# A change to a kernel

A Trainium2 kernel in Tile. Each change is traced through the code before it is run; then its result is given, and at the end why.

## The inputs

From the reference program:

~~~python
D_MODEL = 1024
BATCH = 1
SEQ = 256
DEPTH = 2
HEAD_DIM = 64
N_DIFF_HEADS = 4
DIFF_QK_WIDTH = N_DIFF_HEADS * 2 * HEAD_DIM
DIFF_V_WIDTH = N_DIFF_HEADS * 2 * HEAD_DIM
N_DIL_HEADS = 8
DIL_WIDTH = N_DIL_HEADS * HEAD_DIM
MIX_WIDTH = DIFF_V_WIDTH + DIL_WIDTH
PROJ_WIDTH = 2 * DIFF_QK_WIDTH + DIFF_V_WIDTH + 3 * DIL_WIDTH
DIL_PATTERNS = ((128, 1), (512, 4), (2048, 16))
Q_BLOCK = 128
D_FF = 2816
ROPE_THETA = 10000.0
EPS = 1e-6
SUBLN_EPS = 1e-5
LAMBDA_STD = 0.1
NEG_INF = -1e30
kernel_name = 'hybrid_diffattn_dilated_macaron'
_drawn_inputs = setup_inputs
def setup_inputs(seed: int = 0) -> dict:
    key = jax.random.key(seed)
    ks = jax.random.split(key, 24)
    f32 = jnp.float32
    def nrm(k, shape, scale):
        return jax.random.normal(k, shape, f32) * scale
    def gain(k, shape):
        return 1.0 + 0.02 * jax.random.normal(k, shape, f32)
    return {
        'x': jax.random.normal(ks[0], (BATCH, SEQ, D_MODEL), f32),
        'positions': jnp.arange(SEQ, dtype=jnp.int32),
        'ffn1_norm': gain(ks[1], (DEPTH, D_MODEL)),
        'ffn1_gate': nrm(ks[2], (DEPTH, D_MODEL, D_FF), D_MODEL ** -0.5),
        'ffn1_up': nrm(ks[3], (DEPTH, D_MODEL, D_FF), D_MODEL ** -0.5),
        'ffn1_down': nrm(ks[4], (DEPTH, D_FF, D_MODEL), D_FF ** -0.5),
        'mix_norm': gain(ks[5], (DEPTH, D_MODEL)),
        'w_in': nrm(ks[6], (DEPTH, D_MODEL, PROJ_WIDTH), D_MODEL ** -0.5),
        'lambda_q1': nrm(ks[7], (DEPTH, HEAD_DIM), LAMBDA_STD),
        'lambda_k1': nrm(ks[8], (DEPTH, HEAD_DIM), LAMBDA_STD),
        'lambda_q2': nrm(ks[9], (DEPTH, HEAD_DIM), LAMBDA_STD),
        'lambda_k2': nrm(ks[10], (DEPTH, HEAD_DIM), LAMBDA_STD),
        'subln_gain': gain(ks[11], (DEPTH, 2 * HEAD_DIM)),
        'dil_gain': gain(ks[12], (DEPTH, DIL_WIDTH)),
        'w_out': nrm(ks[13], (DEPTH, MIX_WIDTH, D_MODEL), MIX_WIDTH ** -0.5),
        'ffn2_norm': gain(ks[14], (DEPTH, D_MODEL)),
        'ffn2_gate': nrm(ks[15], (DEPTH, D_MODEL, D_FF), D_MODEL ** -0.5),
        'ffn2_up': nrm(ks[16], (DEPTH, D_MODEL, D_FF), D_MODEL ** -0.5),
        'ffn2_down': nrm(ks[17], (DEPTH, D_FF, D_MODEL), D_FF ** -0.5),
        'final_norm': gain(ks[18], (D_MODEL,)),
    }
def setup_inputs(seed=0):
    import zlib
    import numpy as np
    out = dict(_drawn_inputs(seed))
    spreads = {}
    factors = {'ffn1_norm': 4.203,
     'lambda_q2': 5.68,
     'subln_gain': 19.28,
     'dil_gain': 16.077,
     'ffn2_norm': 6.978,
     'final_norm': 8.395}
    for name, (base, spread) in spreads.items():
        noise = np.random.default_rng([zlib.crc32(name.encode()), seed]).standard_normal(out[name].shape)
        drawn = base * np.exp(spread * noise) if base else spread * noise
        out[name] = __import__('jax').numpy.asarray(drawn.astype(out[name].dtype))
    for name, factor in factors.items():
        out[name] = (out[name] * factor).astype(out[name].dtype)
    return out
~~~

## The kernel

This version passes the check below. Parts that the changes do not touch are left out, as marked.

~~~python
import math
from contextlib import ExitStack
import numpy as np
import concourse.bass as bass
import concourse.tile as tile
from concourse import mybir
from concourse.masks import make_identity
from concourse._compat import with_exitstack
F32 = mybir.dt.float32
F32R = mybir.dt.float32r
BF16 = mybir.dt.bfloat16
I32 = mybir.dt.int32
AF = mybir.ActivationFunctionType
ALU = mybir.AluOpType
AX = mybir.AxisListType
PSUM = bass.MemoryType.PSUM
P = 128
D = 1024
S = 256
DEPTH = 2
DFF = 2816
HD = 64
NH_DIFF = 4
NH_DIL = 8
PROJ = 3072
KD = D // P
KF = DFF // P
NT = S // P
THETA = 10000.0
EPS = 1e-6
SUBLN_EPS = 1e-5
NEG = -1e30
DIL_PATTERNS = ((128, 1), (512, 4), (2048, 16))
MAGIC = float(1.5 * 2**23)
GU = 256
ROOMS = (("A", 4), ("C", 4), ("F", 2), ("G", 1), ("H", 1), ("B", 4), ("D", 4), ("E", 2))
HK = KF // 2
DOWN = [(0, 2)] + [(k, 4) for k in range(2, KF, 4)]
def _two_pi_parts():
    parts, rest = [], 2.0 * math.pi
    for n in (9, 21, 33, 45):
        c = math.floor(rest * 2.0**n) / 2.0**n
        parts.append(c)
        rest -= c
    return parts
WARM, X1, X2, X3 = 3, 3, 8, 13
CHUNKS = (("dil", "q"), ("dil", "k"), ("dif", "q"), ("dif", "k"), ("dil", "v"), ("dif", "v"))
STEPS = [(0, d, k) for k0 in (0, 4) for d in range(4) for k in (k0, k0 + 2)]
STEPS += [(c, d, k) for c in range(1, 4) for d in range(4) for k in range(0, KD, 2)]
STEPS += [(c, t, k) for c in range(4, 6) for t in range(NT) for k in range(KD)]
PLAN = {
    8: "tick",
    10: "norm",
    11: "tick tick,p copy,0,0,v swap,0,0",
    13: "tick,p",
    14: "tick,p",
    16: "table",
    17: "tick,p",
    18: "rope,0,0,p",
    19: "copy,0,1,v swap,0,1 copy,0,2 copy,0,3,v",
    21: "swap,0,2",
    22: "tick,p rope,0,1 tick,p rope,0,2,q",
    23: "copy,1,0,v swap,0,3 rope,0,3 swap,1,0",
    27: "copy,1,1",
    29: "tick",
    32: "swap,1,1 rope,1,0,q copy,1,2",
    33: "rope,1,1,p swap,1,2 copy,1,3 rope,1,2",
    36: "score,dil,1,0",
    37: "swap,1,3 rope,1,3",
    38: "copy,2,0,v",
    39: "tick,p",
    40: "exp,dil,1,0,0 exp,dil,1,1,0 tick,p tick,p tick,p score,dil,1,1 exp,dil,1,0,1 exp,dil,1,1,1 turnp,dil,1,0",
    41: "copy,2,1,v",
    42: "score,dil,0,0 exp,dil,0,0,0",
    43: "swap,2,0 tick rope,2,0",
    44: "exp,dil,0,1,0",
    45: "swap,2,1",
    46: "copy,2,2 turnp,dil,1,1",
    48: "turnp,dil,1,2,v tick,p",
    49: "copy,2,3,v swap,2,2 swap,2,3",
    50: "turnp,dil,0,0 turnp,dil,0,1",
    51: "tick,p",
    52: "rope,2,1 rope,2,2,p rope,2,3,q",
    55: "copy,3,0",
    56: "tick",
    57: "tick",
    60: "swap,3,0",
    61: "rope,3,0,q",
    62: "copy,3,1,v swap,3,1 rope,3,1",
    63: "tick,p",
    64: "turnp,dil,1,3 copy,3,2,v swap,3,2 score,dif,1,0 copy,3,3,v",
    65: "rope,3,2,p exp,dif,1,0,0",
    67: "swap,3,3 rope,3,3,p tick,p tick,p",
    68: "exp,dif,1,1,0 score,dif,1,1 exp,dif,1,0,1",
    70: "exp,dif,1,1,1 differ,1",
    71: "tick",
    72: "value,4,0 score,dif,0,0",
    74: "exp,dif,0,0,0",
    75: "exp,dif,0,1,0 differ,0",
    79: "avdil,0,0 tick",
    81: "value,4,1",
    82: "tick,p",
    83: "avdil,0,1 turnp,dif,1,0,v tick",
    84: "tick",
    85: "ndil,0",
    86: "avdil,1,0 turnp,dif,0,0",
    87: "avdil,1,1 value,5,0 merge,dil,0",
    88: "avdif,0",
    89: "ndil,1 ndif,0",
    91: "merge,dil,1",
    95: "value,5,1 turnp,dif,1,1,v merge,dif,0 avdif,1",
    96: "ndif,1",
    97: "tick,p",
    98: "merge,dif,1 tick,p",
    103: "tick",
    108: "tick tick,p tick",
}
@with_exitstack
def trunk_kernel(ctx: ExitStack, tc: tile.TileContext, a: dict, out: bass.AP):
    nc = tc.nc
    V, A, T, G = nc.vector, nc.scalar, nc.tensor, nc.gpsimd
    cpool = ctx.enter_context(tc.tile_pool(name="cpool", bufs=1))
    wpool = ctx.enter_context(tc.tile_pool(name="wpool", bufs=1))
    spool = ctx.enter_context(tc.tile_pool(name="spool", bufs=2))
    big = ctx.enter_context(tc.tile_pool(name="big", bufs=1))
    pp = ctx.enter_context(tc.tile_pool(name="pp", bufs=1, space=PSUM))
    def acc(name):
        return pp.tile([P, 512], F32, tag="acc", name=name, bufs=4)
    def trb(name):
        return pp.tile([P, 512], F32, tag="tr", name=name, bufs=2)
    def scb(name):
        return pp.tile([P, 512], F32, tag="sc", name=name, bufs=2)
    def room(tag, shape, dt, name):
        return big.tile([P, *shape], dt, tag=f"room{tag}", name=name)
    ENGINE, COPY = {"v": V, "p": G}, {"a": A.copy, "v": V.tensor_copy}
    ORDERED = {mybir.EngineType.PE, mybir.EngineType.DVE, mybir.EngineType.Activation}
    region = []
    def ordered(on):
        if on:
            region.append(tc.manual_schedule(engines=ORDERED))
            region[-1].__enter__()
        else:
            region.pop().__exit__(None, None, None)
    ident = cpool.tile([P, P], F32, tag="ident", name="ident")
    make_identity(nc, ident)
    xt = cpool.tile([P, NT, D], F32, tag="xt", name="xt")
    x = cpool.tile([P, KD, S], F32, tag="x", name="x")
    expo = cpool.tile([P, 4], F32, tag="expo", name="expo")
    V.memset(expo, -0.5)
    euler = cpool.tile([P, 2 * DEPTH], F32, tag="euler", name="euler")
    V.memset(euler, float(np.float32(math.e)))
    ones = cpool.tile([P, P], F32, tag="ones", name="ones")
# ... lines 153 to 155 left out
    for _ in range(WARM):
        T.matmul(warm[:, :P], ones, ones, start=True, stop=True)
    gains = cpool.tile([P, 6 * KD], F32, tag="gains", name="gains")
    stream = []
    for l in range(DEPTH):
        def ffn_w(gate, up, down, rows):
            for c in range(DFF // GU):
                for kh in range(2):
                    stream.append(("gu", (gate, up), l, c, kh))
            if rows:
                for kp in range(HK):
                    stream.append(("row", down, l, kp))
            else:
                for hf in range(2):
                    for k, n in DOWN:
                        stream.append(("half", down, l, hf, k, n))
# ... lines 172 to 179 left out
    split, raws = [], []
    state = {"loaded": 0, "taken": 0, "freed": 0}
    def load(between=None):
        i = state["loaded"]
        state["loaded"] += 1
        s = stream[i]
        raw = wpool.tile([P, 2048], F32, tag="raw", name=f"raw{i}", bufs=3)
        n = 2048
        if s[0] == "gu":
            (gate, up), l, c, kh = s[1:]
            r3 = raw.rearrange("p (k c) -> p k c", c=512)
            for k, nk in ((0, 1), (1, 1), (2, 2)) if i == 0 else ((0, 2), (2, 2)) if i == 1 else ((0, 4),):
                if between:
                    between()
                for j, w in enumerate((gate, up)):
                    nc.sync.dma_start(
                        r3[:, k:k + nk, j * GU:(j + 1) * GU],
                        a[w][l, kh * 512 + k * P:kh * 512 + (k + nk) * P, c * GU:(c + 1) * GU].rearrange(
                            "(k p) c -> p k c", p=P),
                    )
        elif s[0] == "col":
            w, l, c, kh = s[1:]
            nc.sync.dma_start(
                raw.rearrange("p (k c) -> p k c", c=512),
                a[w][l, kh * 512:(kh + 1) * 512, c * 512:(c + 1) * 512].rearrange("(k p) c -> p k c", p=P),
            )
        elif s[0] == "half":
            w, l, hf, k, nk = s[1:]
            n = nk * 512
            nc.sync.dma_start(
                raw[:, :n].rearrange("p (k c) -> p k c", c=512),
                a[w][l, k * P:(k + nk) * P, hf * 512:(hf + 1) * 512].rearrange("(k p) c -> p k c", p=P),
            )
        else:
            w, l, kp = s[1:]
            nc.sync.dma_start(
                raw.rearrange("p (k c) -> p k c", c=D),
                a[w][l, kp * 256:(kp + 1) * 256, :].rearrange("(k p) c -> p k c", p=P),
            )
        raws.extend((raw[:, h * 1024:(h + 1) * 1024], f"{i}{h}") for h in range(n // 1024))
    def split_next(parts=1, low="v"):
        while not raws:
            load()
        raw, name = raws.pop(0)
        hi = wpool.tile([P, 1024], F32R, tag="hi", name=f"hi{name}", bufs=8)
        lo = wpool.tile([P, 1024], F32R, tag="lo", name=f"lo{name}", bufs=8)
        split.append((hi, lo))
        out = []
        for p in range(parts):
            sl = slice(p * 1024 // parts, (p + 1) * 1024 // parts)
            out.append(lambda sl=sl: A.copy(hi[:, sl], raw[:, sl]))
            out.append(lambda sl=sl: ENGINE[low].tensor_sub(lo[:, sl], raw[:, sl], hi[:, sl].bitcast(F32)))
        return out
    total = sum(s[5] // 2 if s[0] == "half" else 2 for s in stream)
    def take(n):
        while len(split) < state["taken"] + n:
            for f in split_next():
                f()
        state["taken"] += n
        return split[state["taken"] - n:state["taken"]]
    def free(n):
        state["freed"] += n
    def tick(n, low="v"):
        got = []
        while len(got) < n and len(split) < min(state["freed"] + 8, total):
            got.append(split_next(low=low))
        return got
    def ticks(n, low="v"):
        for one in tick(n, low):
            for f in one:
                f()
    def mm3(ps, xh, xl, wh, wl, start, stop):
        T.matmul(ps, xh, wh, start=start, stop=False)
        T.matmul(ps, xh, wl, start=False, stop=False)
        T.matmul(ps, xl, wh, start=False, stop=stop)
    def rstd_of(ss, n, eps, w, name):
        ms = spool.tile([P, 4], F32, tag="ms", name=f"ms_{name}", bufs=4)
        r = spool.tile([P, 4], F32, tag="rs", name=f"rs_{name}", bufs=4)
        V.tensor_scalar(ms[:, :w], ss[:, :w], 1.0 / n, eps, op0=ALU.mult, op1=ALU.add)
        G.tensor_tensor(r[:, :w], ms[:, :w], expo[:, :w], ALU.pow)
        return r
    def sumsq(src, n, name):
        ss = spool.tile([P, 4], F32, tag="ss", name=f"ss_{name}", bufs=4)
        junk = spool.tile([P, 512], BF16, tag="junk", name=f"junk_{name}", bufs=1)
        A.activation(junk[:, :n], src, AF.Square, accum_out=ss[:, 0:1])
        return ss
    class Normed:
        def __init__(self, gcol, name):
            self.gcol, self.name = gcol, name
            self.xs = [None] * KD
            self.r = self.row = self.sq = None
        def high(self, k, src):
            g = gains[:, self.gcol + k:self.gcol + k + 1]
            self.xs[k] = big.tile([P, 2, S], F32R, tag=f"xs{k}", name=f"xs{k}_{self.name}")
            A.activation(self.xs[k][:, 0], src, AF.Copy, scale=g)
        def low(self, k, src):
            g = gains[:, self.gcol + k:self.gcol + k + 1]
            xs = self.xs[k]
            V.scalar_tensor_tensor(xs[:, 1], src, g, xs[:, 0].bitcast(F32), op0=ALU.mult, op1=ALU.subtract)
        def square(self, k):
            if self.sq is None:
                self.sq = spool.tile([P, S], F32, tag="sq", name=f"sq_{self.name}", bufs=2)
                A.square(self.sq, x[:, k])
            else:
                one = spool.tile([P, S], F32, tag="sqk", name=f"sq{k}_{self.name}", bufs=2)
                A.square(one, x[:, k])
                G.tensor_add(self.sq, self.sq, one)
        def scale(self):
            if self.r is None:
                ps = trb(f"ssp_{self.name}")
                for t in range(NT):
                    T.matmul(ps[:, 2 * t:2 * t + 1], self.sq[:, t * P:(t + 1) * P], ones[:, 0:1], start=True, stop=True)
                self.r = rstd_of(ps.rearrange("p (t o) -> p t o", o=2)[:, 0:NT, 0], D, EPS, NT, self.name)
        def diag(self):
            self.dg = spool.tile([P, S], F32, tag="diag", name=f"diag_{self.name}", bufs=1)
            for t in range(NT):
                V.tensor_scalar(self.dg[:, t * P:(t + 1) * P], ident, self.r[:, t:t + 1], None, op0=ALU.mult)
        def scale_row(self):
            pr = trb(f"rowp_{self.name}")
            T.matmul(pr[:, :S], ones, self.dg, start=True, stop=True)
            self.row = spool.tile([P, S], F32, tag="row", name=f"row_{self.name}", bufs=2)
            A.copy(self.row, pr[:, :S])
    def mmw(ps, xs, wh, wl, start, stop, part="both"):
        def low():
            T.matmul(ps[:, :S], wl, xs[:, 0], start=False, stop=False)
        def high():
            T.matmul(ps, wh, xs.rearrange("p j s -> p (j s)"), start=start, stop=stop)
        if part != "both":
            (high if part == "high" else low)()
            return
        for f in ((high, low) if start else (low, high)):
            f()
    def half_of(ps, name):
        o = spool.tile([P, S], F32, tag="half", name=f"half_{name}", bufs=4)
        A.copy(o, ps[:, S:])
        return o
    class Hidden:
        def __init__(self, nm):
            self.nm, self.tiles, self.n = nm, [], 0
        def next(self):
            f = len(self.tiles)
            for tag, n in ROOMS:
                if f < n:
                    break
                f -= n
            if f == 0:
                self.cur = room(tag, [n, 2, S], F32R, f"h{tag}_{self.nm}")
            self.tiles.append(self.cur[:, f])
            return self.tiles[-1]
    ORDERS = {
# ... lines 330 to 336 left out
    def chore(n):
        for _ in range(min(n, len(chores))):
            chores.pop(0)()
    def up(nx, nm, first, before=None, meanwhile=None):
        hid = Hidden(nm)
        after, left = [], []
        def split_h():
            if left:
                u, hb = left.pop()
                A.copy(hb[:, 0], u)
                V.tensor_sub(hb[:, 1], u, hb[:, 0].bitcast(F32))
        def finish(f, psg, psu):
# ... lines 349 to 354 left out
            g = spool.tile([P, S], F32, tag="g", name=f"g{f}_{nm}", bufs=2)
            u = spool.tile([P, S], F32, tag="u", name=f"u{f}_{nm}", bufs=2)
# ... lines 357 to 410 left out
        return hid.tiles
    def back(groups, src, nm, evac, nxt, beside=None):
        for hf in range(2):
            accs = [(acc, acc, acc, acc, scb, scb, trb, trb)[hf * 4 + d](f"{nm}{hf}{d}") for d in range(4)]
# ... lines 415 to 449 left out
    def down(hs, nx, nm, nxt):
        def evac(pair):
            os = [half_of(ps, f"d{dt}_{nm}") for dt, ps in pair]
            for o, (dt, ps) in zip(os, pair):
                V.tensor_add(o, ps[:, :S], o)
            for o, (dt, ps) in zip(os, pair):
                V.scalar_tensor_tensor(o, o, 0.5, nx.row, op0=ALU.mult, op1=ALU.mult)
            for o, (dt, ps) in zip(os, pair):
                V.tensor_add(x[:, dt], x[:, dt], o)
        back([range(k, k + n) for k, n in DOWN], lambda k: hs[k], f"dn{nm}", evac, nxt)
    def turned_back(t):
        for hf in range(2):
            ps = trb(f"xb{t}{hf}")
            for k in range(4):
                T.transpose(ps[:, k * P:(k + 1) * P], x[:, hf * 4 + k, t * P:(t + 1) * P], ident)
            A.copy(xt[:, t, hf * 512:(hf + 1) * 512], ps)
    def last_down(hs, nx, gain):
        rh = spool.tile([P, NT], F32, tag="rh", name="rh", bufs=1)
# ... lines 468 to 471 left out
        for gi, kps in enumerate([(0,)] + [(k, k + 1) for k in range(1, HK, 2)]):
            w = take(2 * len(kps))
            end = kps[-1] == HK - 1
            for t in range(NT):
                tsl = slice(t * P, (t + 1) * P)
                ss = spool.tile([P, 4], F32, tag="ss", name=f"ss_fin{t}", bufs=4) if end else None
                for pi, (ps, c0, n) in enumerate(pieces[t]):
# ... lines 479 to 486 left out
                    junk = spool.tile([P, 512], BF16, tag="junk", name=f"junkf{t}{pi}", bufs=1)
# ... lines 488 to 496 left out
                    r = spool.tile([P, 1], F32, tag="rfin", name=f"rfin{t}", bufs=2)
# ... lines 498 to 500 left out
                    else:
                        V.scalar_tensor_tensor(r, ss[:, 2:3], 1.0 / D, ss[:, 3:4], op0=ALU.mult, op1=ALU.add)
                    G.tensor_tensor(r, r, expo[:, 0:1], ALU.pow)
                    if t == 0:
                        A.activation(xt[:, t], xt[:, t], AF.Copy, scale=r)
                        nc.sync.dma_start(out[0, t * P:(t + 1) * P, :], xt[:, t])
                    else:
                        V.tensor_scalar(xt[:, t, 0:512], gain[0], r, None, op0=ALU.mult)
                        nc.sync.dma_start(out[0, t * P:(t + 1) * P, 0:512], xt[:, t, 0:512])
                        A.activation(xt[:, t, 512:], gain[1], AF.Copy, scale=r)
                        nc.scalar.dma_start(out[0, t * P:(t + 1) * P, 512:], xt[:, t, 512:])
                ticks(2)
            free(len(w))
    def later(f, *args, **kw):
        chores.append(lambda: f(*args, **kw))
    def rope_tables():
        flat = xt.rearrange("p t d -> p (t d)")
        pf, n, nh, nl, ang, tr = (flat[:, c:c + S] for c in (0, 256, 512, 768, 1536, 1792))
        nc.sync.dma_start(pf.bitcast(I32), a["positions"].partition_broadcast(P))
        inv = cpool.tile([P, 2], F32, tag="inv", name="inv")
        nc.sync.dma_start(inv, a["inv"])
        later(V.tensor_copy, pf, pf.bitcast(I32))
        cs = [cpool.tile([P, S], F32, tag=f"cs{j}", name=f"cs{j}") for j in range(2)]
        two = np.float32(2 * math.pi)
        for j in range(2):
            later(V.tensor_scalar, ang, pf, inv[:, 0:1], None, op0=ALU.mult)
            later(V.tensor_scalar, n, ang, 1.0 / (2 * math.pi), 0.25 if j == 0 else 0.0, op0=ALU.mult, op1=ALU.add)
            later(V.tensor_scalar, n, n, MAGIC, -MAGIC, op0=ALU.add, op1=ALU.add)
            later(V.tensor_scalar, nh, n, 1.0 / 4096, MAGIC, op0=ALU.mult, op1=ALU.add)
            later(V.tensor_scalar, nh, nh, -MAGIC, None, op0=ALU.add)
            later(V.scalar_tensor_tensor, nl, nh, -4096.0, n, op0=ALU.mult, op1=ALU.add)
            for c in _two_pi_parts():
                later(V.scalar_tensor_tensor, ang, nh, -4096.0 * c, ang, op0=ALU.mult, op1=ALU.add)
                later(V.scalar_tensor_tensor, ang, nl, -c, ang, op0=ALU.mult, op1=ALU.add)
            if j == 0:
                later(V.tensor_scalar, ang, ang, 0.5 * math.pi, None, op0=ALU.add)
            later(V.tensor_scalar, n, ang, 1.0 / (2 * math.pi), MAGIC, op0=ALU.mult, op1=ALU.add)
            later(V.tensor_scalar, n, n, -MAGIC, None, op0=ALU.add)
            later(V.scalar_tensor_tensor, ang, n, -float(two), ang, op0=ALU.mult, op1=ALU.add)
            later(V.scalar_tensor_tensor, ang, n, -(2 * math.pi - float(two)), ang, op0=ALU.mult, op1=ALU.add)
            later(V.tensor_scalar, ang, ang, 3.1415925, -3.1415925, op0=ALU.min, op1=ALU.max)
            later(A.activation, cs[j] if j == 0 else tr, ang, AF.Sin)
        later(V.tensor_scalar, cs[1], tr, inv[:, 1:2], None, op0=ALU.mult)
        return cs
    def small_of():
        lam_init = [0.8 - 0.6 * math.exp(-0.3 * l) for l in range(DEPTH)]
        d, e = (cpool.tile([P, 2, DEPTH], F32, tag=f"lam{n}", name=f"lam{n}") for n in "de")
        neg = cpool.tile([P, DEPTH], F32, tag="lamn", name="lamn")
        sg = cpool.tile([P, DEPTH], F32, tag="subg", name="subg")
        nc.sync.dma_start(sg, a["subln_gain"].rearrange("l p -> p l"))
        for j in range(2):
            vq, vk = (xt[:, 1, (2 * j + i) * DEPTH * HD:(2 * j + i + 1) * DEPTH * HD] for i in range(2))
            nc.sync.dma_start(vq, a[f"lambda_q{j + 1}"].rearrange("l e -> (l e)").partition_broadcast(P))
            nc.sync.dma_start(vk, a[f"lambda_k{j + 1}"].rearrange("l e -> (l e)").partition_broadcast(P))
            later(V.tensor_mul, vq, vq, vk)
            later(V.reduce_sum, d[:, j], vq.rearrange("p (l e) -> p l e", e=HD), axis=AX.X)
        base = np.float32(math.e)
        d2, e2 = (v.rearrange("p j l -> p (j l)") for v in (d, e))
        later(G.tensor_tensor, e2, euler, d2, ALU.pow)
        later(V.tensor_scalar, d2, d2, (math.e - float(base)) / float(base), 1.0, op0=ALU.mult, op1=ALU.add)
        later(V.tensor_mul, e2, e2, d2)
        later(V.tensor_sub, neg, e[:, 1], e[:, 0])
        for l in range(DEPTH):
            later(V.tensor_scalar, neg[:, l:l + 1], neg[:, l:l + 1], -lam_init[l], None, op0=ALU.add)
            later(V.tensor_scalar, sg[:, l:l + 1], sg[:, l:l + 1], 1.0 - lam_init[l], None, op0=ALU.mult)
        return [(neg[:, l:l + 1], sg[:, l:l + 1]) for l in range(DEPTH)]
    def mixer(l, nx, cs, consts, nxt):
        nm = f"m{l}"
        neglam, sg = small[l]
        dg = spool.tile([P, 512], F32, tag="dilg", name=f"dilg{l}", bufs=1)
        nc.sync.dma_start(dg, a["dil_gain"][l].partition_broadcast(P))
        csr = []
        def tables():
            nx.diag()
            pr = trb(f"rowp_{nm}")[:, :S]
            T.matmul(pr, ones, nx.dg, start=True, stop=True)
            for j in range(2):
                csr.append(spool.tile([P, S], F32, tag=f"csr{j}", name=f"csr{j}_{nm}", bufs=1))
                V.tensor_mul(csr[j], pr, cs[j])
        qT, kT, vs, es, dens, PT, prs, mrg, pjs, plain, swapped, outs, scs, qk = ({} for _ in range(14))
        def project_turned(c, d, w, ks):
            if (c, d) not in pjs:
                pjs[c, d] = acc(f"pj{c}{d}_{nm}")
            ps = pjs[c, d][:, :S]
            for k in ks:
                hi, lo = (v[:, (k % 2) * 512 + d * P:(k % 2) * 512 + (d + 1) * P] for v in w[k // 2])
                T.matmul(ps, hi, nx.xs[k][:, 0], start=k == 0, stop=False)
                T.matmul(ps, hi, nx.xs[k][:, 1], start=False, stop=False)
                T.matmul(ps, lo, nx.xs[k][:, 0], start=False, stop=k == KD - 1)
        def project(c, t, w, ks):
            if (c, t) not in pjs:
                pjs[c, t] = acc(f"pj{c}{t}_{nm}")
            tsl = slice(t * P, (t + 1) * P)
            for k in ks:
                hi, lo = w[k // 2]
                sl = slice((k % 2) * 512, (k % 2 + 1) * 512)
                mm3(pjs[c, t], nx.xs[k][:, 0, tsl], nx.xs[k][:, 1, tsl], hi[:, sl], lo[:, sl], k == 0, k == KD - 1)
        def copy(c, d, copies="a"):
            plain[c, d] = spool.tile([P, S], F32, tag="qn", name=f"qn{c}{d}_{nm}", bufs=3)
            COPY[copies](plain[c, d], pjs.pop((c, d))[:, :S])
        def swap(c, d):
            qs = swapped[c, d] = spool.tile([P, S], F32, tag="qs", name=f"qs{c}{d}_{nm}", bufs=4)
            for b in range(4):
                to, of = (slice(v * 32, (v + 1) * 32) for v in (b, b ^ 1))
                V.tensor_copy(qs[to], plain[c, d][of])
        def rope(c, d, adds="v"):
            fam, what = CHUNKS[c]
            if fam not in qk:
                qk[fam] = room("A" if fam == "dil" else "D", [2, 4, S], F32, f"qk{fam}_{nm}")
                qT[fam], kT[fam] = qk[fam][:, 0], qk[fam][:, 1]
            o, qs = qk[fam][:, what == "k", d], swapped.pop((c, d))
            V.tensor_mul(o, plain.pop((c, d)), csr[0])
            ENGINE["p" if adds == "q" else "v"].tensor_mul(qs, qs, csr[1])
            ENGINE["v" if adds == "v" else "p"].tensor_add(o, o, qs)
        def late(t):
            if "late" not in prs:
                prs["late"] = room("A", [4, 512], F32, f"late_{nm}")
            return prs["late"][:, t]
        def value(c, t):
            fam = CHUNKS[c][0]
            ps, r = pjs.pop((c, t)), nx.r[:, t:t + 1]
            if fam == "dil":
                v = room("GH"[t], [NH_DIL, HD + 1], F32, f"vdil{t}_{nm}")
                V.memset(v[:, :, HD:HD + 1], 1.0)
                A.activation(v[:, :, 0:HD], ps.rearrange("p (h e) -> p h e", e=HD), AF.Copy, scale=r)
            else:
                if t == 0:
                    v = late(3).rearrange("p (h e) -> p h e", e=2 * HD)
                else:
                    v = room("F", [NH_DIFF, 2 * HD], F32, f"vdif{t}_{nm}")
                A.activation(v, ps.rearrange("p (h e) -> p h e", e=2 * HD), AF.Copy, scale=r)
            vs[fam, t] = v
        def scores(fam, t, g):
            nk = (t + 1) * P
            per = 512 // nk
            for j in range(2):
                scs[fam, t, j, g] = scb(f"sc{fam}{t}{j}{g}_{nm}").rearrange("p (h k) -> p h k", k=nk)
            for i in range(per):
                hp = g * per + i
                for j in range(2):
                    rows = slice(j * HD, (j + 1) * HD)
                    T.matmul(scs[fam, t, j, g][:, i], qT[fam][rows, hp, t * P:(t + 1) * P], kT[fam][rows, hp, :nk],
                             start=True, stop=True)
        def expos(fam, t, j, g):
            nk = (t + 1) * P
            per = 512 // nk
            mask = consts[f"mask_{fam}"]
            if (fam, t) not in es:
                es[fam, t] = room("EB"[t], [4 // per * 2, per, nk], F32, f"ex{fam}{t}_{nm}")
                if fam == "dif":
                    dens[t] = spool.tile([P, 8], F32, tag="den", name=f"den{t}_{nm}", bufs=2)
            s3, mk = scs.pop((fam, t, j, g)), mask[:, (2 - t - 1) * P:]
            mx = spool.tile([P, 4], F32, tag="mx", name=f"mx{fam}{t}{j}{g}_{nm}", bufs=4)
            for i in range(per):
                h = 2 * (g * per + i) + j
                e = expo_of(fam, t, h)
                V.tensor_tensor_reduce(e, s3[:, i], mk, -(HD ** -0.5), 3e38, ALU.add, ALU.min, mx[:, i:i + 1])
                A.activation(e, e, AF.Exp, bias=mx[:, i:i + 1], scale=-1.0,
                             accum_out=dens[t][:, h:h + 1] if fam == "dif" else None)
        def expo_of(fam, t, h):
            per = 4 // (t + 1)
            return es[fam, t][:, (h % 2) * (4 // per) + (h // 2) // per, (h // 2) % per]
        def differ(t):
            d3 = dens[t].rearrange("p (h j) -> p h j", j=2)
            rd = spool.tile([P, 2, 4], F32, tag="rd", name=f"rd{t}_{nm}", bufs=2)
            V.reciprocal(rd[:, 0], d3[:, :, 0])
            V.reciprocal(rd[:, 1], d3[:, :, 1])
            cf = spool.tile([P, 4], F32, tag="cf", name=f"cf{t}_{nm}", bufs=2)
            V.scalar_tensor_tensor(cf, d3[:, :, 0], neglam, rd[:, 1], op0=ALU.mult, op1=ALU.mult)
            for h in range(NH_DIFF):
                e1, e2 = expo_of("dif", t, 2 * h), expo_of("dif", t, 2 * h + 1)
                V.scalar_tensor_tensor(e1, e2, cf[:, h:h + 1], e1, op0=ALU.mult, op1=ALU.add)
            dens[t] = rd
        def turn_p(fam, t, b, copies="a"):
            heads = range(NH_DIL) if fam == "dil" else range(0, 8, 2)
            if (fam, t) not in prs:
                prs[fam, t] = room("FC"[t], [2 * (t + 1), 512], F32, f"PTdil{t}_{nm}") if fam == "dil" else None
            o = prs[fam, t][:, b] if fam == "dil" else late(t + b)
            o = o.rearrange("p (k c) -> p k c", c=P)
# ... lines 680 to 685 left out
        def attend_dif(t):
            p3 = outs["ps", t] = scb(f"avf{t}_{nm}").rearrange("p (h e) -> p h e", e=2 * HD)
            for h in range(NH_DIFF):
                for kt in range(t + 1):
                    T.matmul(p3[:, h], PT["dif", t, 2 * h, kt], vs["dif", kt][:, h], start=kt == 0, stop=kt == t)
        def norm_dif(t):
            p3, rd = outs.pop(("ps", t)), dens[t]
            ss = spool.tile([P, 4], F32, tag="ss", name=f"ssf{t}_{nm}", bufs=4)
            junk = spool.tile([P, 512], BF16, tag="junk", name=f"jf{t}_{nm}", bufs=1)
            for h in range(NH_DIFF):
                A.activation(junk[:, :P], p3[:, h], AF.Square, scale=rd[:, 0, h:h + 1], accum_out=ss[:, h:h + 1])
            r = rstd_of(ss, 2 * HD, SUBLN_EPS, 4, f"f{t}_{nm}")
            V.tensor_mul(r, r, rd[:, 0])
            o = spool.tile([P, NH_DIFF, 2 * HD], F32, tag="mo", name=f"mof{t}_{nm}", bufs=2)
            V.tensor_mul(o, p3, r.unsqueeze(2).to_broadcast([P, NH_DIFF, 2 * HD]))
            outs["dif", t] = o.rearrange("p h e -> p (h e)")
        def attend_dil(t, g):
            if g == 0:
                outs[t] = (spool.tile([P, NH_DIL, HD], F32, tag="mo", name=f"mol{t}_{nm}", bufs=2),
                           spool.tile([P, NH_DIL], F32, tag="rdl", name=f"rdl{t}_{nm}", bufs=2))
# ... lines 706 to 715 left out
        def norm_dil(t):
            of = outs[t][0].rearrange("p h e -> p (h e)")
            r = rstd_of(sumsq(of, 512, f"l{t}_{nm}"), 512, EPS, 1, f"l{t}_{nm}")
            V.scalar_tensor_tensor(of, of, r[:, 0:1], dg, op0=ALU.mult, op1=ALU.mult)
            outs["dil", t] = of
        def merge(fam, t):
            o, gain = outs[fam, t], sg if fam == "dif" else None
            tp = trb(f"trm{fam}{t}_{nm}")
            for k in range(4):
                T.transpose(tp[:, k * P:(k + 1) * P], o[:, k * P:(k + 1) * P], ident)
            t3 = tp.rearrange("p (k c) -> p k c", c=P)
            tsl = slice(t * P, (t + 1) * P)
            if t == 0:
                mrg[fam] = room("D" if fam == "dil" else "B", [4, 2, S], F32R, f"mg{fam}_{nm}")
            mh, ml = mrg[fam][:, :, 0, tsl], mrg[fam][:, :, 1, tsl]
            if gain is None:
                A.copy(mh, t3)
                V.tensor_sub(ml, t3, mh.bitcast(F32))
            else:
                A.activation(mh, t3, AF.Copy, scale=gain[:, 0:1])
                V.scalar_tensor_tensor(ml, t3, gain[:, 0:1], mh.bitcast(F32), op0=ALU.mult, op1=ALU.subtract)
        JOBS = {"norm": nx.scale, "table": tables, "copy": copy, "swap": swap, "rope": rope, "score": scores, "exp": expos, "differ": differ,
                "turnp": turn_p, "value": value, "avdif": attend_dif, "avdil": attend_dil, "ndif": norm_dif,
                "ndil": norm_dil, "merge": merge, "tick": lambda low="v": ticks(1, low)}
        def beside(step):
            for job in PLAN.get(step, "").split():
                what, *args = job.split(",")
                JOBS[what](*(int(v) if v.isdigit() else v for v in args))
        for i, (c, d, k) in enumerate(STEPS):
            if d == 0 and k == 0:
                w = take(4)
            if c < 4:
                project_turned(c, d, w, (k, k + 1))
            else:
                project(c, d, w, [k])
            if i + 1 == len(STEPS) or STEPS[i + 1][0] > c:
                free(4)
            beside(i)
        def evac(pair):
            os = [half_of(ps, f"w{dt}_{nm}") for dt, ps in pair]
            for dt, ps in pair:
                V.tensor_add(x[:, dt], ps[:, :S], x[:, dt])
            for o, (dt, ps) in zip(os, pair):
                V.tensor_add(x[:, dt], x[:, dt], o)
        back((range(4, 8), range(4)), lambda k: mrg["dif" if k < 4 else "dil"][:, k % 4], f"wo{nm}", evac, nxt,
             lambda i: beside(len(STEPS) + i))
    def load_x(c0, c1):
        nc.sync.dma_start(xt[:, :, c0:c1], a["x"][0, :, c0:c1].rearrange("(t p) c -> p t c", p=P))
    norms = []
    def load_norm(i):
        norms.append(cpool.tile([2 * KD, P], F32, tag=f"norm{i}", name=f"norm{i}"))
        (nc.sync if i else nc.gpsimd).dma_start(
            norms[i], a[("ffn1_norm", "mix_norm", "ffn2_norm")[i]].rearrange("l (k p) -> (l k) p", p=P))
    def turn_norm(i):
        gp = trb(f"gainp{i}")
        T.transpose(gp[:, :2 * KD], norms[i], ident[:2 * KD, :2 * KD])
        A.copy(gains[:, 2 * KD * i:2 * KD * (i + 1)], gp[:, :2 * KD])
    load_norm(0)
    xs_in = [(0, 128), (128, 256), (256, 512), (512, 768), (768, 1024)]
    for _ in range(3):
# ... lines 776 to 778 left out
    nx = Normed(0, "in")
    xin = {}
    def x_in(i):
        for f in {0: (lambda: x_first(),), X1: (lambda: x_turn(2),), X2: (lambda: x_turn(4),),
                  X3: (lambda: x_turn(6),), 24: (x_rest,)}.get(i, ()):
            f()
    def x_turned(k, place, n):
        ps = xin[k] = place(f"xin{k}")
        for j in range(n):
            for t in range(NT):
                T.transpose(ps[:, j * S + t * P:j * S + (t + 1) * P], xt[:, t, (k + j) * P:(k + j + 1) * P], ident)
        return ps
    x_ss = []
    def x_first():
        todo = split_next(2)
        for k in range(2):
            ps = x_turned(k, scb, 1)
            if k == 0:
                turn_norm(0)
            nx.high(k, ps[:, :S])
            todo[2 * k]()
            nx.low(k, ps[:, :S])
            todo[2 * k + 1]()
        for k in range(2):
            A.copy(x[:, k], xin[k][:, :S])
    def x_turn(k):
        ps = x_turned(k, scb if k == 6 else trb, 2)
# ... lines 806 to 812 left out
        if k == 2:
            x_ss.append(spool.tile([P, 4], F32, tag="ss", name="ss_in", bufs=4))
        ss = x_ss[0]
        if k < 6:
            hf = k // 4
            for t in range(NT):
                junk = spool.tile([P, 512], BF16, tag="junk", name=f"junk_in{t}{hf}", bufs=1)
# ... lines 820 to 829 left out
    def x_rest():
        nx.scale_row()
    cs, consts, small, gain = [], {}, [], None
    def rope_consts():
        for i in (1, 2):
            turn_norm(i)
        small.extend(small_of())
        cs.append(rope_tables())
        for name, w in (("mask_dil", 256), ("mask_dif", 256)):
            consts[name] = cpool.tile([P, w], F32, tag=name, name=name)
            nc.sync.dma_start(consts[name], a[name])
    ordered(True)
    for l in range(DEPTH):
# ... lines 843 to 845 left out
        nx, nxt = nxt, Normed((4 + l) * KD, f"s{l}")
        mixer(l, nx, cs[0], consts, nxt)
        nx = nxt
# ... lines 849 to 853 left out
        else:
            gain = []
            for hf in range(2):
                gain.append(spool.tile([P, 512], F32, tag="gain", name=f"gain{hf}", bufs=2))
                nc.sync.dma_start(gain[hf], a["final_norm"][hf * 512:(hf + 1) * 512].partition_broadcast(P))
            hs = up(nx, f"s{l}", "late", None, {3 + 2 * t: lambda t=t: turned_back(t) for t in range(NT)})
            last_down(hs, nx, gain)
    ordered(False)
_INS = ['x', 'positions', 'ffn1_norm', 'ffn1_gate', 'ffn1_up', 'ffn1_down', 'mix_norm', 'w_in', 'lambda_q1',
        'lambda_k1', 'lambda_q2', 'lambda_k2', 'subln_gain', 'dil_gain', 'w_out', 'ffn2_norm', 'ffn2_gate',
        'ffn2_up', 'ffn2_down', 'final_norm']
def _constants():
    inv = np.float32(1.0) / (np.float32(THETA) ** (np.arange(0, HD, 2, dtype=np.float32) / np.float32(HD)))
    d = np.arange(P)[:, None] + P - np.arange(2 * P)[None, :]
    mult = np.zeros((P, 2 * P), np.float32)
    for window, dilation in DIL_PATTERNS:
        mult += (d >= 0) & (d <= window) & (d % dilation == 0)
    return {
        "inv": np.stack([np.tile(inv, 4), np.tile(np.repeat([-1, 1], HD // 2), 2)], axis=1).astype(np.float32),
        "mask_dil": (HD ** 0.5 * np.where(mult > 0, np.log(np.maximum(mult, 1.0)), NEG)).astype(np.float32),
        "mask_dif": np.where(d >= 0, 0.0, NEG).astype(np.float32),
    }
def kernel(**inputs):
    import concourse.bacc as _bacc
    from concourse.bass_utils import run_bass_kernel_spmd as _run
    nc = _bacc.Bacc("TRN2", target_bir_lowering=False, num_devices=1)
    arrays, aps = {}, {}
    given = {name: np.ascontiguousarray(inputs[name]) for name in _INS}
    for name, arr in {**given, **_constants()}.items():
        arrays[f"in_{name}_dram"] = arr
        aps[name] = nc.dram_tensor(f"in_{name}_dram", arr.shape, mybir.dt.from_np(arr.dtype), kind="ExternalInput").ap()
    shape = given["x"].shape
    out = nc.dram_tensor("out_0_dram", shape, F32, kind="ExternalOutput").ap()
# ... lines 887 to 891 left out
~~~

## The check

Each version is built for the chip and then run in the instruction-level simulator with its race detector on. The run must end, and the outputs must be finite and agree with the reference within bounds. A version can fail by a data race, a semaphore race, a deadlock, NaN or inf, wrong values, a read of memory that it has not written, or a refusal by the build. The simulator fills memory that was never written with NaN and refuses most reads of bytes that still belong to an earlier tile. Tile gives a tile its slot at its first write; tiles of one tag take their slots in the order in which the code first writes them, while other ready work may be reordered; a deadlock over slots is found when the kernel is built.

## Change 1, to the kernel above

~~~diff
--- before.py
+++ after.py
@@ -51,66 +51,52 @@
 PLAN = {
     8: "tick",
     10: "norm",
-    11: "tick tick,p copy,0,0,v swap,0,0",
+    11: "tick tick",
     13: "tick,p",
     14: "tick,p",
     16: "table",
-    17: "tick,p",
-    18: "rope,0,0,p",
-    19: "copy,0,1,v swap,0,1 copy,0,2 copy,0,3,v",
-    21: "swap,0,2",
-    22: "tick,p rope,0,1 tick,p rope,0,2,q",
-    23: "copy,1,0,v swap,0,3 rope,0,3 swap,1,0",
-    27: "copy,1,1",
-    29: "tick",
-    32: "swap,1,1 rope,1,0,q copy,1,2",
-    33: "rope,1,1,p swap,1,2 copy,1,3 rope,1,2",
-    36: "score,dil,1,0",
-    37: "swap,1,3 rope,1,3",
-    38: "copy,2,0,v",
-    39: "tick,p",
-    40: "exp,dil,1,0,0 exp,dil,1,1,0 tick,p tick,p tick,p score,dil,1,1 exp,dil,1,0,1 exp,dil,1,1,1 turnp,dil,1,0",
-    41: "copy,2,1,v",
-    42: "score,dil,0,0 exp,dil,0,0,0",
-    43: "swap,2,0 tick rope,2,0",
-    44: "exp,dil,0,1,0",
-    45: "swap,2,1",
-    46: "copy,2,2 turnp,dil,1,1",
-    48: "turnp,dil,1,2,v tick,p",
-    49: "copy,2,3,v swap,2,2 swap,2,3",
-    50: "turnp,dil,0,0 turnp,dil,0,1",
-    51: "tick,p",
-    52: "rope,2,1 rope,2,2,p rope,2,3,q",
-    55: "copy,3,0",
-    56: "tick",
-    57: "tick",
-    60: "swap,3,0",
-    61: "rope,3,0,q",
-    62: "copy,3,1,v swap,3,1 rope,3,1",
-    63: "tick,p",
-    64: "turnp,dil,1,3 copy,3,2,v swap,3,2 score,dif,1,0 copy,3,3,v",
-    65: "rope,3,2,p exp,dif,1,0,0",
-    67: "swap,3,3 rope,3,3,p tick,p tick,p",
-    68: "exp,dif,1,1,0 score,dif,1,1 exp,dif,1,0,1",
-    70: "exp,dif,1,1,1 differ,1",
-    71: "tick",
-    72: "value,4,0 score,dif,0,0",
-    74: "exp,dif,0,0,0",
-    75: "exp,dif,0,1,0 differ,0",
-    79: "avdil,0,0 tick",
-    81: "value,4,1",
-    82: "tick,p",
-    83: "avdil,0,1 turnp,dif,1,0,v tick",
-    84: "tick",
-    85: "ndil,0",
-    86: "avdil,1,0 turnp,dif,0,0",
-    87: "avdil,1,1 value,5,0 merge,dil,0",
-    88: "avdif,0",
-    89: "ndil,1 ndif,0",
-    91: "merge,dil,1",
-    95: "value,5,1 turnp,dif,1,1,v merge,dif,0 avdif,1",
-    96: "ndif,1",
-    97: "tick,p",
+    17: "rope,0,0,p rope,0,1,p",
+    19: "tick",
+    20: "tick,p",
+    24: "rope,1,0",
+    26: "tick,p",
+    28: "tick",
+    32: "rope,1,1",
+    35: "tick,p",
+    36: "score,dil,1 exp,dil,1,0 exp,dil,1,2 exp,dil,1,1 exp,dil,1,3",
+    40: "tick,p rope,2,0,p",
+    42: "turnp,dil,1,0 turnp,dil,1,1",
+    44: "tick",
+    46: "score,dil,0 exp,dil,0,0 exp,dil,0,2 exp,dil,0,1 exp,dil,0,3",
+    47: "turnp,dil,1,2 turnp,dil,1,3",
+    48: "tick,p rope,2,1,p",
+    50: "tick",
+    52: "tick,p",
+    53: "turnp,dil,0,0 turnp,dil,0,1",
+    56: "rope,3,0,p",
+    57: "tick tick,p",
+    61: "tick",
+    64: "rope,3,1",
+    65: "tick,p",
+    67: "tick",
+    68: "score,dif,1 exp,dif,1,0 exp,dif,1,1 exp,dif,1,2 exp,dif,1,3",
+    70: "tick,p",
+    72: "value,4,0 differ,1",
+    74: "score,dif,0 exp,dif,0,0 exp,dif,0,1 exp,dif,0,2 exp,dif,0,3",
+    76: "tick,p",
+    77: "turnp,dif,1,0",
+    78: "differ,0 tick",
+    80: "value,4,1 avdil,0,0 avdil,0,1",
+    81: "tick,p turnp,dif,1,1,v",
+    83: "turnp,dif,0,0 ndil,0 tick",
+    84: "avdil,1,0 avdil,1,1",
+    86: "tick,p ndil,1",
+    88: "value,5,0 merge,dil,0",
+    90: "avdif,0 ndif,0",
+    92: "merge,dil,1",
+    94: "tick",
+    95: "value,5,1",
+    96: "merge,dif,0 avdif,1 ndif,1",
     98: "merge,dif,1 tick,p",
     103: "tick",
     108: "tick tick,p tick",
@@ -515,9 +501,9 @@
         chores.append(lambda: f(*args, **kw))
     def rope_tables():
         flat = xt.rearrange("p t d -> p (t d)")
-        pf, n, nh, nl, ang, tr = (flat[:, c:c + S] for c in (0, 256, 512, 768, 1536, 1792))
+        pf, n, nh, nl, ang = (flat[:, c:c + S] for c in (0, 256, 512, 768, 1536))
         nc.sync.dma_start(pf.bitcast(I32), a["positions"].partition_broadcast(P))
-        inv = cpool.tile([P, 2], F32, tag="inv", name="inv")
+        inv = cpool.tile([P, 1], F32, tag="inv", name="inv")
         nc.sync.dma_start(inv, a["inv"])
         later(V.tensor_copy, pf, pf.bitcast(I32))
         cs = [cpool.tile([P, S], F32, tag=f"cs{j}", name=f"cs{j}") for j in range(2)]
@@ -539,8 +525,7 @@
             later(V.scalar_tensor_tensor, ang, n, -float(two), ang, op0=ALU.mult, op1=ALU.add)
             later(V.scalar_tensor_tensor, ang, n, -(2 * math.pi - float(two)), ang, op0=ALU.mult, op1=ALU.add)
             later(V.tensor_scalar, ang, ang, 3.1415925, -3.1415925, op0=ALU.min, op1=ALU.max)
-            later(A.activation, cs[j] if j == 0 else tr, ang, AF.Sin)
-        later(V.tensor_scalar, cs[1], tr, inv[:, 1:2], None, op0=ALU.mult)
+            later(A.activation, cs[j], ang, AF.Sin)
         return cs
     def small_of():
         lam_init = [0.8 - 0.6 * math.exp(-0.3 * l) for l in range(DEPTH)]
@@ -575,16 +560,19 @@
             pr = trb(f"rowp_{nm}")[:, :S]
             T.matmul(pr, ones, nx.dg, start=True, stop=True)
             for j in range(2):
-                csr.append(spool.tile([P, S], F32, tag=f"csr{j}", name=f"csr{j}_{nm}", bufs=1))
-                V.tensor_mul(csr[j], pr, cs[j])
-        qT, kT, vs, es, dens, PT, prs, mrg, pjs, plain, swapped, outs, scs, qk = ({} for _ in range(14))
+                csr.append(spool.tile([P, 1 + j, S], F32, tag=f"csr{j}", name=f"csr{j}_{nm}", bufs=1))
+                V.tensor_mul(csr[j][:, 0], pr, cs[j])
+            V.tensor_scalar(csr[1][:, 1], csr[1][:, 0], -1.0, None, op0=ALU.mult)
+        vs, es, dens, PT, prs, mrg, pjs, outs, scs, qk = ({} for _ in range(10))
         def project_turned(c, d, w, ks):
-            if (c, d) not in pjs:
-                pjs[c, d] = acc(f"pj{c}{d}_{nm}")
-            ps = pjs[c, d][:, :S]
+            g, j = d // 2, d % 2
+            if (c, g) not in pjs:
+                pjs[c, g] = acc(f"pj{c}{g}_{nm}")
+            ps = pjs[c, g][:, j * S:(j + 1) * S]
             for k in ks:
-                hi, lo = (v[:, (k % 2) * 512 + d * P:(k % 2) * 512 + (d + 1) * P] for v in w[k // 2])
-                T.matmul(ps, hi, nx.xs[k][:, 0], start=k == 0, stop=False)
+                hi, lo = (v.rearrange("p (k g i j e) -> p k g i j e", k=2, g=2, i=4, j=2)[:, k % 2, g, :, j]
+                          for v in w[k // 2])
+                T.matmul(ps, hi, nx.xs[k][:, 0], start=k == 0 and (c > 0 or j == 0), stop=False)
                 T.matmul(ps, hi, nx.xs[k][:, 1], start=False, stop=False)
                 T.matmul(ps, lo, nx.xs[k][:, 0], start=False, stop=k == KD - 1)
         def project(c, t, w, ks):
@@ -595,23 +583,16 @@
                 hi, lo = w[k // 2]
                 sl = slice((k % 2) * 512, (k % 2 + 1) * 512)
                 mm3(pjs[c, t], nx.xs[k][:, 0, tsl], nx.xs[k][:, 1, tsl], hi[:, sl], lo[:, sl], k == 0, k == KD - 1)
-        def copy(c, d, copies="a"):
-            plain[c, d] = spool.tile([P, S], F32, tag="qn", name=f"qn{c}{d}_{nm}", bufs=3)
-            COPY[copies](plain[c, d], pjs.pop((c, d))[:, :S])
-        def swap(c, d):
-            qs = swapped[c, d] = spool.tile([P, S], F32, tag="qs", name=f"qs{c}{d}_{nm}", bufs=4)
-            for b in range(4):
-                to, of = (slice(v * 32, (v + 1) * 32) for v in (b, b ^ 1))
-                V.tensor_copy(qs[to], plain[c, d][of])
-        def rope(c, d, adds="v"):
+        def rope(c, g, adds="v"):
             fam, what = CHUNKS[c]
             if fam not in qk:
                 qk[fam] = room("A" if fam == "dil" else "D", [2, 4, S], F32, f"qk{fam}_{nm}")
-                qT[fam], kT[fam] = qk[fam][:, 0], qk[fam][:, 1]
-            o, qs = qk[fam][:, what == "k", d], swapped.pop((c, d))
-            V.tensor_mul(o, plain.pop((c, d)), csr[0])
-            ENGINE["p" if adds == "q" else "v"].tensor_mul(qs, qs, csr[1])
-            ENGINE["v" if adds == "v" else "p"].tensor_add(o, o, qs)
+            o = qk[fam][:, int(what == "k"), 2 * g:2 * g + 2]
+            p3 = pjs.pop((c, g)).rearrange("p (j s) -> p j s", s=S)
+            turn = spool.tile([P, 2, S], F32, tag="turn", name=f"turn{c}{g}_{nm}", bufs=3)
+            V.tensor_mul(o, p3, csr[0].to_broadcast([P, 2, S]))
+            V.tensor_mul(turn, p3, csr[1])
+            ENGINE[adds].tensor_add(o, o, turn[:, ::-1])
         def late(t):
             if "late" not in prs:
                 prs["late"] = room("A", [4, 512], F32, f"late_{nm}")
@@ -630,36 +611,35 @@
                     v = room("F", [NH_DIFF, 2 * HD], F32, f"vdif{t}_{nm}")
                 A.activation(v, ps.rearrange("p (h e) -> p h e", e=2 * HD), AF.Copy, scale=r)
             vs[fam, t] = v
-        def scores(fam, t, g):
+        def scores(fam, t):
             nk = (t + 1) * P
-            per = 512 // nk
-            for j in range(2):
-                scs[fam, t, j, g] = scb(f"sc{fam}{t}{j}{g}_{nm}").rearrange("p (h k) -> p h k", k=nk)
-            for i in range(per):
-                hp = g * per + i
+            for i in range(4):
+                scs[fam, t, i] = (scb if i < 2 else acc)(f"sc{fam}{t}{i}_{nm}")[:, :2 * nk].rearrange(
+                    "p (g k) -> p g k", k=nk)
+            q, k = qk[fam][:, 0], qk[fam][:, 1]
+            for g in range(2):
                 for j in range(2):
-                    rows = slice(j * HD, (j + 1) * HD)
-                    T.matmul(scs[fam, t, j, g][:, i], qT[fam][rows, hp, t * P:(t + 1) * P], kT[fam][rows, hp, :nk],
-                             start=True, stop=True)
-        def expos(fam, t, j, g):
+                    for i in range(4):
+                        rows = slice(i * 32, (i + 1) * 32)
+                        T.matmul(scs[fam, t, i][:, g], q[rows, 2 * g + j, t * P:(t + 1) * P], k[rows, 2 * g + j, :nk],
+                                 start=j == 0, stop=j == 1)
+        def expos(fam, t, i):
             nk = (t + 1) * P
-            per = 512 // nk
             mask = consts[f"mask_{fam}"]
             if (fam, t) not in es:
-                es[fam, t] = room("EB"[t], [4 // per * 2, per, nk], F32, f"ex{fam}{t}_{nm}")
+                es[fam, t] = room("EB"[t], [8, nk], F32, f"ex{fam}{t}_{nm}")
                 if fam == "dif":
                     dens[t] = spool.tile([P, 8], F32, tag="den", name=f"den{t}_{nm}", bufs=2)
-            s3, mk = scs.pop((fam, t, j, g)), mask[:, (2 - t - 1) * P:]
-            mx = spool.tile([P, 4], F32, tag="mx", name=f"mx{fam}{t}{j}{g}_{nm}", bufs=4)
-            for i in range(per):
-                h = 2 * (g * per + i) + j
+            s3, mk = scs.pop((fam, t, i)), mask[:, (2 - t - 1) * P:]
+            mx = spool.tile([P, 2], F32, tag="mx", name=f"mx{fam}{t}{i}_{nm}", bufs=4)
+            for g in range(2):
+                h = 4 * g + i
                 e = expo_of(fam, t, h)
-                V.tensor_tensor_reduce(e, s3[:, i], mk, -(HD ** -0.5), 3e38, ALU.add, ALU.min, mx[:, i:i + 1])
-                A.activation(e, e, AF.Exp, bias=mx[:, i:i + 1], scale=-1.0,
+                V.tensor_tensor_reduce(e, s3[:, g], mk, -(HD ** -0.5), 3e38, ALU.add, ALU.min, mx[:, g:g + 1])
+                A.activation(e, e, AF.Exp, bias=mx[:, g:g + 1], scale=-1.0,
                              accum_out=dens[t][:, h:h + 1] if fam == "dif" else None)
         def expo_of(fam, t, h):
-            per = 4 // (t + 1)
-            return es[fam, t][:, (h % 2) * (4 // per) + (h // 2) // per, (h // 2) % per]
+            return es[fam, t][:, h]
         def differ(t):
             d3 = dens[t].rearrange("p (h j) -> p h j", j=2)
             rd = spool.tile([P, 2, 4], F32, tag="rd", name=f"rd{t}_{nm}", bufs=2)
@@ -734,7 +714,7 @@
             else:
                 A.activation(mh, t3, AF.Copy, scale=gain[:, 0:1])
                 V.scalar_tensor_tensor(ml, t3, gain[:, 0:1], mh.bitcast(F32), op0=ALU.mult, op1=ALU.subtract)
-        JOBS = {"norm": nx.scale, "table": tables, "copy": copy, "swap": swap, "rope": rope, "score": scores, "exp": expos, "differ": differ,
+        JOBS = {"norm": nx.scale, "table": tables, "rope": rope, "score": scores, "exp": expos, "differ": differ,
                 "turnp": turn_p, "value": value, "avdif": attend_dif, "avdil": attend_dil, "ndif": norm_dif,
                 "ndil": norm_dil, "merge": merge, "tick": lambda low="v": ticks(1, low)}
         def beside(step):
@@ -869,7 +849,7 @@
     for window, dilation in DIL_PATTERNS:
         mult += (d >= 0) & (d <= window) & (d % dilation == 0)
     return {
-        "inv": np.stack([np.tile(inv, 4), np.tile(np.repeat([-1, 1], HD // 2), 2)], axis=1).astype(np.float32),
+        "inv": np.tile(inv, 4)[:, None].astype(np.float32),
         "mask_dil": (HD ** 0.5 * np.where(mult > 0, np.log(np.maximum(mult, 1.0)), NEG)).astype(np.float32),
         "mask_dif": np.where(d >= 0, 0.0, NEG).astype(np.float32),
     }
~~~

### Trace

1. Hunks in order.
- PLAN: `copy` and `swap` jobs go; rope takes (c,g); score takes (fam,t); exp takes (fam,t,i); jobs move between steps.
- `rope_tables`: `tr` and the sign column go; `inv` becomes [P,1]; cs[1] is plain sine.
- `tables`: csr1 becomes [P,2,S], with a negated copy in row 1.
- `project_turned`: two d share one acc bank, weight columns are strided, and the start flag is conditional.
- `rope`: reads PSUM directly; new tag `turn`, bufs 3; reversed read.
- `scores`: four row tiles, banks 2 sc + 2 acc.
- `expos`/`expo_of`: es becomes [8,nk], mx [P,2].
- JOBS and `_constants` follow.

2. Weight view. `"p (k g i j e) -> p k g i j e"`, k=2,g=2,i=4,j=2: e = 1024/32 = 32. `[:, k % 2, g, :, j]` is [P,4,32], steps 64 and 1, so 128 stationary columns. Column (k%2)*512 + g*256 + i*64 + j*32 + e is head 4g+i, half j, element e. It lands on output partition 32i+e. An SBUF operand may carry several step/count pairs after dim 0, so the shape is encodable. The range of the flattened index is 0..1023, in bounds.

3. Can the two halves of a bank spoil each other's accumulation? For c=0, STEPS runs d0 at 0,1; d1 at 2,3; d2 at 4,5; d3 at 6,7; then k=4,6 at 8..15. Step 0, d=0: start=True clears the written bits of the whole bank over four quadrants and writes columns 0:256. Step 2, d=1: `start=k == 0 and (c > 0 or j == 0)` is False. Columns 256:512 have clear bits, so the first matmul overwrites and the next ones add. Step 8, d=0, k=4 adds, since nothing has cleared its bits. d=2 starts g=1's own bank at step 4, d=3 joins it without start. The Trainium skill's PSUM page names this very idiom, first_mm only on the first matmul in the bank with disjoint columns.

4. For c=1: d0 occupies 16..19, d1 20..23. At step 20 j=1 starts and clears the bits, but j=0 has taken its k=7 already; the data stay and nothing more is added there. The same holds for d2/d3 and for c=2,3. PE is in `ORDERED`, so this issue order is kept.

5. Rope arithmetic. Partition 32i+e needs inv[e]; `np.tile(inv, 4)[:, None]` gives (128,1), matching the DMA into [P,1]. csr[0] is r·cos; csr[1][:,0] is r·sin; row 1 is its negative, written before any rope. `o` = (x1 cos, x2 cos). `turn` = (x1 sin, −x2 sin). `turn[:, ::-1]` = (−x2 sin, x1 sin). The sum is (x1 cos − x2 sin, x2 cos + x1 sin), which is what the swapped and signed version gave. Each multiply has one PSUM input and one SBUF input. The add is SBUF only, so "p" on GpSimd is legal. A negative step inside a partition is a describable pattern; slice parsing by the builder is not shown and cannot be settled here.

6. Is everything ready when rope runs? rope 0,0/0,1 at 17: c=0 ended at 15, norm at 10, table at 16. rope 1,0 at 24 (d1 ended 23), 1,1 at 32 (ended 31), 2,0 at 40 (39), 2,1 at 48 (47), 3,0 at 56 (55), 3,1 at 64 (63). Each follows its last matmul. Both families are complete at 36 and 68, when their scores begin.

7. Scores. For i, rows 32i..32i+31 of slot 2g+j of q and k hold half j of head 4g+i. Two K=32 matmuls, j=0 start and j=1 stop, give the 64-term dot product. Do different row tiles meet in one bank? `scs[fam, t, i]` is one tile per i: i=0,1 in sc, i=2,3 in acc, four distinct banks. Within bank i the order is (g0,j0),(g0,j1),(g1,j0),(g1,j1), all on one row tile. The start of g=1 clears bits only after g=0 is complete. Start partition 96 with 32 rows is a listed tile position, and K=32 does not cross it. Widths: t=1 gives 2·256=512 columns, t=0 gives 256, within a bank.

8. acc slots, 4 of them. Step 16: pj00, pj01, pj10 live, 3. Step 24: pj10, pj11. Step 32: pj11, pj20. Step 36: pj20 + two score tiles, 3. Step 40: pj20, pj21, with score tiles possibly unread, 4. Their readers stand earlier in program order anyway. Step 46: pj21 + 2. Step 68: pj40 + 2. Step 74: pj41 + 2 (pj40 read at 72). Steps 80, 88: pj50, pj51. Step 96: `back` takes 4 acc; value,5,1 at 95 precedes it. No allocation waits for a later job. The sc tag has 2 slots, and every score pair is consumed in the same beside entry; avdif,0 is drained by ndif,0. attend_dil's bank line is left out.

9. exp. `h = 4 * g + i`; expo_of returns row h of [8,nk]. The calls cover i=0..3, so all 8 rows and, for dif, all 8 dens columns are written before differ (68→72, 74→78). Differ pairs 2h and 2h+1, the original ordering. mx columns 0 and 1 are each written before use as bias. turn_p's inner lines are left out; the printed `expo_of` interface is unchanged.

10. Rooms, one slot each. A: qk dil until score 46, then late from 77. D: qk dif until 74, mg dil at 88. B: ex dil1 36, turned 42 and 47; ex dif1 68, turned 77 and 81; mg dif 96. E: ex dil0 46, turned 53; ex dif0 74, turned 83. F: PTdil0 53, read by avdil at 80, then vdif1 95. C: PTdil1 42..84. G/H: 72 and 80, before avdil. late rows: turnp uses 1, 2, 0, value,5,0 uses 3, no clash. No overlapping need.

11. mo tag, 2 slots: mol0 at 80, mol1 at 84, mof0 at 90 after merge,dil,0 at 88, mof1 at 96 after merge,dil,1 at 92. avdif,0 at 90 has value 5,0 (88) and turnp (83). avdif,1 at 96 has value 5,1 (95) and turnp 81. merge,dif,0 at 96 and merge,dif,1 at 98: the dil group k=4..7 comes first in `back`, and merge,dif,1 keeps its old place. How fast the left-out loop reaches the dif group is not visible.

12. Ticks. `take` splits on its own if ticks fell short, and `tick` is bounded by freed+8, so changed tick positions alter timing only. Space: qn 3 KiB + qs 4 KiB removed; turn 6 KiB + csr1 1 KiB added; net zero.

13. Removed chore: sine goes straight into cs[1] in cpool, with no reader of `tr` left. Nothing reads qT, kT, plain or swapped in the printed lines; `scores` takes q and k from qk[fam].

14. Weighing: no printed line leads to a fault. The riskiest access is the start-less j=1 accumulation of c=0; next come the four row tiles, closed by one bank per i. The remaining doubt is builder acceptance of the reversed slice, the split stationary pattern or start partition 96. A pass is forecast.

Verdict before the run: it passes the check (chance of passing: 80 in 100).

### Result

The version was refused by the build.

~~~text
AssertionError: matmul: the stationary operand (lhsT) lowers to [[1024, 128], [64, 4], [1, 32]], which must be a [K, M] pattern with exactly one free dimension (got 3 dims including the partition dim); slice or rearrange lhsT so its free dims merge (the compiler back end: "RHS AP can only have one free dimension")
  line 868, in kernel: trunk_kernel(tc, aps, out)
  line 827, in trunk_kernel: mixer(l, nx, cs[0], consts, nxt)
  line 728, in mixer: project_turned(c, d, w, (k, k + 1))
  line 575, in project_turned: T.matmul(ps, hi, nx.xs[k][:, 0], start=k == 0 and (c > 0 or j == 0), stop=False)
~~~

## Why change 1 failed

Another version passed the same check. Against the failing version (the hunks that bear on the fault; 5 others are left out):

~~~diff
--- before.py
+++ after.py
@@ -202,15 +207,20 @@
                 raw.rearrange("p (k c) -> p k c", c=D),
                 a[w][l, kp * 256:(kp + 1) * 256, :].rearrange("(k p) c -> p k c", p=P),
             )
-        raws.extend((raw[:, h * 1024:(h + 1) * 1024], f"{i}{h}") for h in range(n // 1024))
+        raws.extend((raw[:, h * 1024:(h + 1) * 1024], f"{i}{h}", s[0] == "col" and s[3] in (0, 1, 3, 4)) for h in range(n // 1024))
     def split_next(parts=1, low="v"):
         while not raws:
             load()
-        raw, name = raws.pop(0)
+        raw, name, halves = raws.pop(0)
         hi = wpool.tile([P, 1024], F32R, tag="hi", name=f"hi{name}", bufs=8)
         lo = wpool.tile([P, 1024], F32R, tag="lo", name=f"lo{name}", bufs=8)
         split.append((hi, lo))
         out = []
+        if halves:
+            raw = raw.rearrange("p (h j e) -> p j h e", j=2, e=32)
+            hi, lo = (v.rearrange("p (j h e) -> p j h e", j=2, e=32) for v in (hi, lo))
+            out = [lambda: A.copy(hi, raw), lambda: ENGINE[low].tensor_sub(lo, raw, hi.bitcast(F32))]
+            return out
         for p in range(parts):
             sl = slice(p * 1024 // parts, (p + 1) * 1024 // parts)
             out.append(lambda sl=sl: A.copy(hi[:, sl], raw[:, sl]))
@@ -566,13 +576,14 @@
         vs, es, dens, PT, prs, mrg, pjs, outs, scs, qk = ({} for _ in range(10))
         def project_turned(c, d, w, ks):
             g, j = d // 2, d % 2
-            if (c, g) not in pjs:
-                pjs[c, g] = acc(f"pj{c}{g}_{nm}")
-            ps = pjs[c, g][:, j * S:(j + 1) * S]
+            apart = c == 0
+            if (c, g, j * apart) not in pjs:
+                pjs[c, g, j * apart] = (scb if c == 1 else acc)(f"pj{c}{d}_{nm}")
+            ps = pjs[c, g, j * apart][:, j * (not apart) * S:][:, :S]
             for k in ks:
-                hi, lo = (v.rearrange("p (k g i j e) -> p k g i j e", k=2, g=2, i=4, j=2)[:, k % 2, g, :, j]
-                          for v in w[k // 2])
-                T.matmul(ps, hi, nx.xs[k][:, 0], start=k == 0 and (c > 0 or j == 0), stop=False)
+                c0 = j * 512 + (k % 2) * 256 + g * P
+                hi, lo = (v[:, c0:c0 + P] for v in w[k // 2])
+                T.matmul(ps, hi, nx.xs[k][:, 0], start=k == 0, stop=False)
                 T.matmul(ps, hi, nx.xs[k][:, 1], start=False, stop=False)
                 T.matmul(ps, lo, nx.xs[k][:, 0], start=False, stop=k == KD - 1)
         def project(c, t, w, ks):
~~~

The message pins the fault to the first `T.matmul` in `project_turned`. There `hi` comes from `v.rearrange("p (k g i j e) -> p k g i j e", k=2, g=2, i=4, j=2)[:, k % 2, g, :, j]`. Indexing `j` away leaves i with step 64 and count 4, and e with step 1 and count 32. They would merge only if the outer step were 32·1 = 32. At 64 the pattern stays `[[1024, 128], [64, 4], [1, 32]]`, with two free dimensions. The rule, which comes from the message, is that the stationary operand must be [K, M] with exactly one free dimension. The first call, c=0, d=0, k=0, already breaks it, so the build stops there.

The kernel before the change sliced from `(k % 2) * 512 + d * P` to `(k % 2) * 512 + (d + 1) * P`, one contiguous run of 128 columns.

The repair moves the permutation to the split. For the four rope chunks, `split_next` writes `hi` and `lo` in (j h e) order through the rearranged `A.copy` and `tensor_sub`. `project_turned` then takes `v[:, c0:c0 + P]` with `c0 = j * 512 + (k % 2) * 256 + g * P`. Those 128 columns hold the same heads and halves, now adjacent. That is a cure: the same product is computed from a legal operand. The same hunk also gives the two halves of c=0 separate banks, takes the banks of c=1 from `scb` and sets `start=k == 0` throughout; those lines have no bearing on the pattern that the message names.

On a chip. The build refuses this version, so no program exists and nothing reaches a chip.

The trace in hindsight. Step 2 went wrong. It worked out steps 64 and 1 correctly, then closed with "An SBUF operand may carry several step/count pairs after dim 0, so the shape is encodable." That is the Trainium skill's general SBUF statement on operand patterns; it was assumed to cover the stationary operand, which has a stricter rule. The printed code gave a warning: every earlier stationary operand whose slicing is printed is a plain slice or a whole tile, while `project_turned` newly hands over a gapped one, and 64 is not 32·1. Step 14 did list "the split stationary pattern" as a doubt, but without testing whether its dimensions merge, and its statement that "no printed line leads to a fault" was false.

The recounted figures hold: the start flags in steps 3 and 4, the ready steps in 6, and the space in 12, with 7 KiB removed and 7 KiB added. No printed hunk of the passing version touches the reversed slice doubted in steps 5 and 14, or the four-row-tile scoring with start partition 96; 5 hunks are left out, and the build of the failing version stopped before reaching either, so the print does not settle them.

To carry over. When a change strides or rearranges the weights passed as a matmul's stationary operand, write its pattern out and check that all free dimensions merge into one; a pattern legal for other SBUF operands is not enough.
